# A change to a kernel

A Trainium2 kernel in Tile for eight cores. Each change is traced through the code before it is run; then its result is given, and at the end why.

## The inputs

From the reference program:

~~~python
D_MODEL = 2048
BATCH = 1
SEQ = 1024
DEPTH = 1
MEM_LEN = 256
EPS = 1e-6
Q_BLOCK = 128
NEG_BIG = 1e9
MLA_HEADS = 8
MLA_NOPE = 128
MLA_ROPE = 64
MLA_V = 128
MLA_Q_RANK = 512
MLA_KV_RANK = 512
ROPE_THETA = 10000.0
NSA_HEADS = 4
NSA_DK = 192
NSA_DV = 128
CMP_LEN = 32
CMP_STRIDE = 16
SLC_LEN = 64
SLC_TOPN = 16
WIN = 512
MEM_HEADS = 4
MEM_DH = 128
MLA_WIDTH = MLA_HEADS * MLA_V
NSA_WIDTH = NSA_HEADS * NSA_DV
MEM_WIDTH = MEM_HEADS * MEM_DH
MIX_WIDTH = MLA_WIDTH + NSA_WIDTH + MEM_WIDTH
IN_SPLITS = (
    MLA_Q_RANK, MLA_KV_RANK, MLA_ROPE, MLA_WIDTH,
    NSA_HEADS * NSA_DK, NSA_DK, NSA_DV, NSA_DK, NSA_DV,
    NSA_DK, NSA_DV, 3 * NSA_HEADS, NSA_WIDTH,
    MEM_WIDTH, MEM_WIDTH,
)
D_IN = sum(IN_SPLITS)
kernel_name = "hybrid_mla_nsa_memory_block"
_drawn_inputs = setup_float32
def setup_float32(seed: int = 0) -> dict:
    key = jax.random.key(0)
    ks = jax.random.split(key, 20)
    def nrm(k, shape, scale):
        return jax.random.normal(k, shape, jnp.float32) * scale
    def gain(k, shape):
        return 1.0 + 0.01 * jax.random.normal(k, shape, jnp.float32)
    return {
        "x": nrm(ks[0], (BATCH, SEQ, D_MODEL), 1.0),
        "mem": nrm(ks[1], (BATCH, MEM_LEN, D_MODEL), 1.0),
        "norm_g": gain(ks[2], (DEPTH, D_MODEL)),
        "w_in": nrm(ks[3], (DEPTH, D_MODEL, D_IN), D_MODEL ** -0.5),
        "q_norm_g": gain(ks[4], (DEPTH, MLA_Q_RANK)),
        "w_uq": nrm(ks[5], (DEPTH, MLA_Q_RANK, MLA_HEADS * (MLA_NOPE + MLA_ROPE)), MLA_Q_RANK ** -0.5),
        "kv_norm_g": gain(ks[6], (DEPTH, MLA_KV_RANK)),
        "w_ukv": nrm(ks[7], (DEPTH, MLA_KV_RANK, MLA_HEADS * (MLA_NOPE + MLA_V)), MLA_KV_RANK ** -0.5),
        "cmp_pe_k": nrm(ks[8], (DEPTH, CMP_LEN, NSA_DK), 0.02),
        "cmp_pe_v": nrm(ks[9], (DEPTH, CMP_LEN, NSA_DV), 0.02),
        "cmp_w1k": nrm(ks[10], (DEPTH, CMP_LEN * NSA_DK, NSA_DK), (CMP_LEN * NSA_DK) ** -0.5),
        "cmp_w2k": nrm(ks[11], (DEPTH, NSA_DK, NSA_DK), NSA_DK ** -0.5),
        "cmp_w1v": nrm(ks[12], (DEPTH, CMP_LEN * NSA_DV, NSA_DV), (CMP_LEN * NSA_DV) ** -0.5),
        "cmp_w2v": nrm(ks[13], (DEPTH, NSA_DV, NSA_DV), NSA_DV ** -0.5),
        "mem_norm_g": gain(ks[14], (DEPTH, D_MODEL)),
        "w_mem_kv": nrm(ks[15], (DEPTH, D_MODEL, 2 * MEM_WIDTH), D_MODEL ** -0.5),
        "w_out": nrm(ks[16], (DEPTH, MIX_WIDTH, D_MODEL), MIX_WIDTH ** -0.5),
        "final_norm_g": gain(ks[17], (D_MODEL,)),
    }
def setup_float32(seed=0):
    import zlib
    import numpy as np
    out = dict(_drawn_inputs(seed))
    spreads = {}
    factors = {'norm_g': 8.0,
     'q_norm_g': 8.0,
     'kv_norm_g': 8.0,
     'cmp_pe_k': 8.0,
     'cmp_pe_v': 64.0,
     'cmp_w1k': 4.211,
     'cmp_w2k': 4.26,
     'mem_norm_g': 8.0,
     'final_norm_g': 31.896}
    for name, (base, spread) in spreads.items():
        noise = np.random.default_rng([zlib.crc32(name.encode()), seed]).standard_normal(out[name].shape)
        drawn = base * np.exp(spread * noise) if base else spread * noise
        out[name] = __import__('jax').numpy.asarray(drawn.astype(out[name].dtype))
    for name, factor in factors.items():
        out[name] = (out[name] * factor).astype(out[name].dtype)
    return out
def setup_inputs():
    return {k: jnp.asarray(v).astype(jnp.bfloat16) for k, v in setup_float32(0).items()}
~~~

## The kernel

This version passes the check below. Parts that the changes do not touch are left out, as marked.

~~~python
import numpy as np
import ml_dtypes
from contextlib import ExitStack
import concourse.bass as bass
import concourse.tile as tile
from concourse import mybir
from concourse.kernels.custom_comms.mesh import (
    tile_mesh_allgather_device,
    tile_mesh_alltoall_device,
)
F32 = mybir.dt.float32
F16 = mybir.dt.float16
BF16 = mybir.dt.bfloat16
ACT = mybir.ActivationFunctionType
ALU = mybir.AluOpType
AX = mybir.AxisListType
NEG = -1e30
GROUPS = [list(range(8))]
ALL = ("core_a", "core_b", "hbm")
OFF_LORA, OFF_KR, OFF_ZMLA, OFF_QN, OFF_KV = 0, 1024, 1088, 2112, 2880
OFF_G, OFF_ZN, OFF_QM, OFF_ZM = 3840, 3852, 4364, 4876
def input_shard_spec():
    return {
        "x": (None, ALL, None),
        "mem": (None, ALL, None),
        "w_mem_kv": (None, None, ALL),
        "cmp_w1k": (None, ALL, None),
        "cmp_w1v": (None, ALL, None),
        "cmp_pe_k": (None, ALL, None),
        "cmp_pe_v": (None, ALL, None),
        "w_uq": (None, None, ALL),
        "w_ukv": (None, None, ALL),
    }
def _tables():
    i = np.arange(128)[:, None]
    msk = np.zeros((2, 128, 1024), np.float32)
    vld = np.zeros((2, 128, 4), np.float32)
    for par in range(2):
# ... lines 39 to 49 left out
    sl = 2.0 ** (-8.0 * np.arange(1, 5) / 4)
# ... lines 51 to 61 left out
        msk=msk.astype(bf), vld=vld, dmask=dmask.astype(bf), ali=ali.astype(np.float16),
        cs=cs.astype(np.float16), id16=np.eye(128, dtype=np.float16), idbf=np.eye(128).astype(bf),
    )
def kernel(tc, ins, outs):
    ET = mybir.EngineType
    with tc.manual_schedule(engines={ET.PE, ET.SP}):
        _body(tc, ins, outs)
def _body(tc, ins, outs):
    nc = tc.nc
    out = outs[0]
    PE, DVE, SC, PL, SP = nc.tensor, nc.vector, nc.scalar, nc.gpsimd, nc.sync
    T = {k: nc.inline_tensor(v, name=f"tab_{k}") for k, v in _tables().items()}
    pid = nc.partition_id()
    par = pid % 2
    hd = pid // 2
    wv = ins["w_in"][0].rearrange("(p k) c -> p k c", k=16)
    NS = 192.0 ** -0.5
    es = ExitStack()
    with es:
        cst = es.enter_context(tc.tile_pool(name="cst", bufs=1))
        wk = es.enter_context(tc.tile_pool(name="wk", bufs=2))
        psA = es.enter_context(tc.tile_pool(name="psA", bufs=2, space=bass.MemoryType.PSUM))
        psT = es.enter_context(tc.tile_pool(name="psT", bufs=2, space=bass.MemoryType.PSUM))
        psC = es.enter_context(tc.tile_pool(name="psC", bufs=2, space=bass.MemoryType.PSUM))
        def A():
            return psA.tile([128, 1024], F32, name="A", tag="A")
        def TF():
            return psT.tile([128, 512], F32, name="T", tag="T")
        def TT():
            return TF()[:].bitcast(F16)
        def C():
            return psC.tile([128, 512], F32, name="C", tag="C")
        xs = cst.tile([128, 2048], BF16, name="xs")
        for h in range(2):
            SP.dma_start(xs[:, h * 1024 : h * 1024 + 1024], ins["x"][0, :, h * 1024 : h * 1024 + 1024])
        id16 = cst.tile([128, 128], F16, name="id16")
        SC.dma_start(id16[:], T["id16"][:])
        gx = cst.tile([128, 16], BF16, name="gx")
        SC.dma_start(gx[:], ins["norm_g"][0].rearrange("(p k) -> p k", k=16))
        gm = cst.tile([128, 16], BF16, name="gm")
        SC.dma_start(gm[:], ins["mem_norm_g"][0].rearrange("(p k) -> p k", k=16))
        mhalf = cst.tile([128, 16], F32, name="mhalf")
        PL.memset(mhalf[:], -0.5)
        st1c = tc.tile_pool(name="st1", bufs=1, side="right")
        s1 = st1c.__enter__()
        atc = tc.tile_pool(name="at", bufs=1)
        at = atc.__enter__()
        e0c = tc.tile_pool(name="e0", bufs=1)
        e0 = e0c.__enter__()
        xT = s1.tile([128, 4, 8, 16, 32], F16, name="xT")
        memT = e0.tile([128, 8, 16, 32], F16, name="memT")
        xts = e0.tile([128, 4, 16, 32], F16, name="xts")
        mts = e0.tile([128, 16, 32], F16, name="mts")
        mt0 = e0.tile([128, 16, 32], F16, name="mt0")
        ms = e0.tile([32, 2048], BF16, name="ms")
        wA = e0.tile([128, 16, 128], BF16, name="wA")
        wB = e0.tile([128, 16, 128], BF16, name="wB")
        wC = s1.tile([128, 16, 128], BF16, name="wC")
        wD = s1.tile([128, 16, 256], BF16, name="wD")
        wE = s1.tile([128, 16, 128], BF16, name="wE")
        wF = s1.tile([128, 16, 128], BF16, name="wF")
        wG = s1.tile([128, 16, 128], BF16, name="wG")
        wmk = e0.tile([128, 16, 128], BF16, name="wmk")
# ... lines 125 to 132 left out
        SP.dma_start(wB[:, :, 64:128], wv[:, :, bass.ds(ob, 64)])
        SP.dma_start(wA[:], wv[:, :, bass.ds(pid * 128 + OFF_LORA, 128)])
        def load(dst, src, on):
            d = SP.dma_start(dst, src)
            tc.add_manual_dep(
                d.ins, on.ins.name,
                mybir.DependencyInfo(mybir.DependencyClass.Sync, mybir.DependencyReason.DATA),
                reason="keeps this load behind the exchange queued before it",
            )
        def rstd_diag(src, p, nm):
            j1 = e0.tile([128, 1024], BF16, name="j1", tag="j1", bufs=1)
            j2 = e0.tile([128, 1024], BF16, name="j2", tag="j2", bufs=1)
            sa = cst.tile([128, 1], F32, name=f"sa{nm}")
            sb = cst.tile([128, 1], F32, name=f"sb{nm}")
            DVE.scalar_tensor_tensor(j2[0:p, :], src[:, 0:1024], 1.0, src[:, 0:1024], ALU.mult, ALU.mult, accum_out=sb[0:p, :])
            SC.activation(j1[0:p, :], src[:, 1024:2048], ACT.Square, accum_out=sa[0:p, :])
            DVE.tensor_scalar(sa[0:p, :], sa[0:p, :], sb[0:p, :], 2048e-6, ALU.add, ALU.add)
            r = cst.tile([128, 1], F32, name=f"r{nm}")
            PL.tensor_tensor(r[0:p, :], sa[0:p, :], mhalf[0:p, 0:1], ALU.pow)
            dg = cst.tile([128, 128], F16, name=f"dg{nm}")
            DVE.tensor_scalar(dg[0:p, 0:p], id16[0:p, 0:p], r[0:p, :], 2048.0 ** 0.5, ALU.mult, ALU.mult)
            return dg
        gxf = cst.tile([128, 16], F32, name="gxf")
        gmf = cst.tile([128, 16], F32, name="gmf")
# ... lines 157 to 164 left out
        def ev_dve(q, k0, k1):
            DVE.tensor_tensor(
                xts[:, :, 4 * q + k0 : 4 * q + k1, :],
                px[q][:, k0 * 128 : k1 * 128].rearrange("p (k c i) -> p c k i", c=4, i=32),
                gxf[:, 4 * q + k0 : 4 * q + k1].unsqueeze(1).unsqueeze(3).to_broadcast([128, 4, k1 - k0, 32]),
                ALU.mult,
            )
        def ev_act(q, k):
            SC.activation(xts[:, :, 4 * q + k, :], px[q][:, k * 128 : k * 128 + 128].rearrange("p (c i) -> p c i", c=4), ACT.Copy, scale=gxf[:, 4 * q + k : 4 * q + k + 1])
# ... lines 174 to 180 left out
        with tc.collective(replica_groups=GROUPS, shared_outs=[xT[:]], sems=4, stream="x") as cc:
# ... lines 182 to 201 left out
        w1kA = at.tile([128, 4, 192], BF16, name="w1kA")
        w1kB = at.tile([128, 2, 192], BF16, name="w1kB")
        w1v = at.tile([128, 4, 128], BF16, name="w1v")
        w1k = ins["cmp_w1k"][0].rearrange("(l d) c -> d l c", d=192)
        peA = at.tile([128, 4], BF16, name="peA")
        peB = at.tile([128, 2], BF16, name="peB")
        peV = at.tile([128, 4], BF16, name="peV")
        pk = ins["cmp_pe_k"][0].rearrange("l d -> d l")
        w2k0 = at.tile([128, 192], BF16, name="w2k0")
        w2k1 = at.tile([128, 192], BF16, name="w2k1")
        w2v = at.tile([128, 128], BF16, name="w2v")
        PL.memset(w2k1[0:64, :], 0.0)
        msk = at.tile([128, 1024], BF16, name="msk")
        vld = at.tile([128, 4], F32, name="vld")
        dmask = at.tile([128, 128], BF16, name="dmask")
        idbf = at.tile([128, 128], BF16, name="idbf")
        cs = at.tile([128, 1024], F16, name="cs")
        ali = T["ali"]
        ksB = at.tile([65, 1024], F16, name="ksB")
        kwB = at.tile([65, 1024], F16, name="kwB")
        kcmB = at.tile([65, 128], F16, name="kcmB")
        wuq_r = at.tile([128, 4, 192], BF16, name="wuq_r")
        wukv_r = at.tile([128, 4, 256], BF16, name="wukv_r")
        gqk = at.tile([128, 8], BF16, name="gqk")
        q1n = at.tile([128, 512], F16, name="q1n")
        q2n = at.tile([65, 512], F16, name="q2n")
        g4 = at.tile([128, 512], F16, name="g4")
        qm = at.tile([128, 512], F16, name="qm")
        def early_loads(on):
            load(w1kA[:], w1k[0:128], on)
            load(w1kB[0:64], w1k[128:192, 0:2, :], on)
            load(w1kB[64:128], w1k[128:192, 2:4, :], on)
            load(w1v[:], ins["cmp_w1v"][0].rearrange("(l d) c -> d l c", d=128), on)
            load(peA[:], pk[0:128], on)
            load(peB[0:64], pk[128:192, 0:2], on)
            load(peB[64:128], pk[128:192, 2:4], on)
            load(peV[:], ins["cmp_pe_v"][0].rearrange("l d -> d l"), on)
        def late_loads(on):
            load(msk[:], T["msk"][:].rearrange("a p c -> p a c")[:, bass.ds(par, 1), :].rearrange("p a c -> p (a c)"), on)
            load(idbf[:], T["idbf"][:], on)
            load(vld[:], T["vld"][:].rearrange("a p c -> p a c")[:, bass.ds(par, 1), :].rearrange("p a c -> p (a c)"), on)
            load(ksB[64:65, :], ali[bass.ds(hd, 1), 0:1024], on)
            load(kwB[64:65, :], ali[bass.ds(hd, 1), 0:1024], on)
            load(kcmB[64:65, :], ali[bass.ds(hd, 1), 1024:1152], on)
            load(wuq_r[:], ins["w_uq"][0].rearrange("(k p) c -> p k c", p=128), on)
            load(wukv_r[:], ins["w_ukv"][0].rearrange("(k p) c -> p k c", p=128), on)
            load(gqk[:, 0:4], ins["q_norm_g"][0].rearrange("(k p) -> p k", p=128), on)
            load(gqk[:, 4:8], ins["kv_norm_g"][0].rearrange("(k p) -> p k", p=128), on)
            load(w2k0[:], ins["cmp_w2k"][0, 0:128, :], on)
            load(w2k1[64:128, :], ins["cmp_w2k"][0, 128:192, :], on)
            load(w2v[:], ins["cmp_w2v"][0], on)
            load(cs[:], T["cs"][:], on)
            load(wG[:], wv[:, :, bass.ds(hd * 128 + OFF_ZM, 128)], on)
            load(wE[:], wv[:, :, bass.ds(hd * 128 + OFF_ZN, 128)], on)
            load(wC[:], wv[:, :, bass.ds(pid * 128 + OFF_ZMLA, 128)], on)
            load(dmask[:], T["dmask"][:], on)
        lora = cst.tile([128, 1024], F16, name="lora")
        ssq_s = cst.tile([128, 8], F32, name="ssq_s")
        kvs = cst.tile([128, 1024], F16, name="kvs")
        sq = e0.tile([128, 1024], BF16, name="sq", tag="sq", bufs=1)
        ones = cst.tile([128, 1], BF16, name="ones")
        PL.memset(ones[:], 1.0)
        def nat(t, c):
            return t[:, 0:1024].rearrange("p (r c i) -> p r c i", c=2, i=64)[:, :, c, :]
        def proj(w, c):
            ps = C()
            first = None
            if isinstance(c, int):
                for q in range(2):
                    for k in range(16):
                        i = PE.matmul(ps[:, q * 256 : q * 256 + 256], w[:, k, :], xT[:, 2 * c + q, :, k, :], start=(k == 0), stop=(k == 15))
                        first = first or i
            else:
                for k in range(16):
                    i = PE.matmul(ps[:], w[:, k, :], xT[:, bass.ds(par * 2, 2), :, k, :].rearrange("p q r i -> p r q i"), start=(k == 0), stop=(k == 15))
                    first = first or i
            return ps, first
        def nat(t, c):
            return t[:, 0:1024].rearrange("p (r c q i) -> p c r q i", c=2, q=2, i=32)[:, c]
        def psv(c):
            return c[:].rearrange("p (q r i) -> p r q i", q=2, i=32)
        c, t0 = proj(wB, 0)
        early_loads(t0)
        DVE.tensor_copy(nat(kvs, 0), psv(c))
        c, t1 = proj(wB, 1)
        PL.memset(wD[:, :, 192:256], 0.0)
# ... lines 288 to 291 left out
        kv_all = cst.tile([128, 8, 1024], F16, name="kv_all")
        tile_mesh_allgather_device(tc, kv_all[:], kvs[:], "R p f -> S p R f", replica_groups=GROUPS, stream="kv")
        c, t2 = proj(wA, 0)
        DVE.tensor_copy(nat(lora, 0), psv(c))
        SC.activation(nat(sq, 0), psv(c), ACT.Square)
        DVE.tensor_tensor(mts[:], mt0[:], gmf[:].unsqueeze(2).to_broadcast([128, 16, 32]), ALU.mult)
        tile_mesh_allgather_device(tc, memT[:].rearrange("p r k i -> p r (k i)"), mts[:].rearrange("p k i -> p (k i)"), "R p f -> S p R f", replica_groups=GROUPS, stream="m")
        c, t3 = proj(wA, 1)
        load(wF[:], wv[:, :, bass.ds(hd * 128 + OFF_QM, 128)], t3)
        load(wmk[:], ins["w_mem_kv"][0].rearrange("(p k) c -> p k c", k=16), t3)
        DVE.tensor_copy(nat(lora, 1), psv(c))
        SC.activation(nat(sq, 1), psv(c), ACT.Square)
        kvf = kv_all[:].rearrange("p r f -> p (r f)")
        kcB = at.tile([128, 1040], F16, name="kcB")
# ... lines 306 to 310 left out
        def add_pe(src, pe, n, nm):
            t = at.tile([128, n, 64], F16, name=f"cp{nm}")
            DVE.tensor_tensor(
                t[:, :, 0:63],
                src.rearrange("p (n l) -> p l n", l=16)[:, 0:n, :],
                pe.unsqueeze(2).to_broadcast([128, n, 63]),
                ALU.add,
            )
            return t
        cpA = add_pe(kvf[:, bass.ds(pid * 4, 1008)], peA[:], 4, "A")
        cpB = add_pe(kcB[:, bass.ds(pid * 4, 1008)], peB[:], 2, "B")
        cpV = add_pe(kvf[:, bass.ds(pid * 4 + 1024, 1008)], peV[:], 4, "V")
        c, t4 = proj(wD[:, :, 0:128], par)
        DVE.tensor_scalar(q1n[:], c[:], NS, None, ALU.mult)
# ... lines 325 to 328 left out
        lora_all = cst.tile([128, 8, 1024], F16, name="lora_all")
        ssq_all = cst.tile([128, 8, 8], F32, name="ssq_all")
        with tc.collective(replica_groups=GROUPS, shared_outs=[lora_all[:], ssq_all[:]], sems=2, stream="lo") as cc:
# ... lines 332 to 335 left out
        c, t5 = proj(wD[:, :, 128:256], par)
# ... lines 337 to 339 left out
        late_loads(t5)
        c = C()
        for m in range(3):
            if m < 2:
                mm = [(w1kA[:, l, 64 * m : 64 * m + 128], cpA[:, l, 0:63]) for l in range(4)]
                mm += [(w1kB[:, l, 64 * m : 64 * m + 128], cpB[:, l, 0:63]) for l in range(2)]
            else:
                mm = [(w1v[:, l, :], cpV[:, l, 0:63]) for l in range(4)]
            for i, (lh, rh) in enumerate(mm):
                PE.matmul(c[:, 64 * m : 64 * m + 63], lh, rh, start=(i == 0), stop=(i == len(mm) - 1))
        hp = at.tile([128, 192], F16, name="hp")
        PL.memset(hp[:], 0.0)
        DVE.tensor_copy(
            hp[:].rearrange("p (m n) -> p m n", n=64)[:, :, 0:63],
            c[:, 0:192].rearrange("p (m n) -> p m n", n=64)[:, :, 0:63],
        )
        hp_all = at.tile([128, 8, 192], F16, name="hp_all")
        tile_mesh_allgather_device(tc, hp_all[:], hp[:], "R p f -> S p R f", replica_groups=GROUPS, stream="cm")
# ... lines 358 to 362 left out
        kmv = cst.tile([128, 256], F16, name="kmv")
        SC.copy(kmv[:], c[:, 0:256])
        e0c.__exit__(None, None, None)
        at2c = tc.tile_pool(name="at2", bufs=1)
        at2 = at2c.__enter__()
        kmv_all = at2.tile([128, 8, 256], F16, name="kmv_all")
# ... lines 369 to 372 left out
        gate = at.tile([128, 4, 3], F32, name="gate")
# ... lines 374 to 377 left out
        def v_nat(src, nm):
            t = TT()
            for b in range(8):
                PE.transpose(t[:, b * 128 : (b + 1) * 128], src[:, b * 128 : (b + 1) * 128], id16[:])
            v = at2.tile([128, 8, 128], F16, name=nm)
            DVE.tensor_copy(v[:].rearrange("p a b -> p (a b)"), t[:])
            return v
        vs = v_nat(kv_all[:, 3, :], "vs")
        vw = v_nat(kv_all[:, 5, :], "vw")
        km = at.tile([128, 256], F16, name="km")
        DVE.tensor_copy(km[:], kmv_all[:, bass.ds(hd, 1), :].rearrange("p a f -> p (a f)"))
        vmT = at.tile([128, 256], F16, name="vmT")
        DVE.tensor_copy(vmT[:], kmv_all[:, bass.ds(hd + 4, 1), :].rearrange("p a f -> p (a f)"))
        t = TT()
        for b in range(2):
            PE.transpose(t[:, b * 128 : (b + 1) * 128], vmT[:, b * 128 : (b + 1) * 128], id16[:])
        vm = at.tile([128, 2, 128], F16, name="vm")
        SC.copy(vm[:].rearrange("p a b -> p (a b)"), t[:, 0:256])
        kcmA = at.tile([128, 128], F16, name="kcmA")
        vcm = at.tile([128, 128], F16, name="vcm")
        def finish_compression():
            hs = at.tile([128, 3, 64], F32, name="hs")
            DVE.reduce_sum(hs[:].rearrange("p m n -> p (m n)"), hp_all[:].rearrange("p r f -> p f r"), axis=AX.X)
            th = at.tile([128, 3, 64], F32, name="hth")
            SC.activation(th[:], hs[:], ACT.Tanh, scale=0.5)
            h = at.tile([128, 3, 128], F16, name="hk")
            PL.memset(h[:], 0.0)
            DVE.scalar_tensor_tensor(h[:, :, 0:63], th[:, :, 0:63], 1.0, hs[:, :, 0:63], ALU.add, ALU.mult)
            c = C()
            PE.matmul(c[:, 0:128], w2k0[:, 0:128], h[:, 0, :], start=True, stop=False)
            PE.matmul(c[:, 0:128], w2k1[:, 0:128], h[:, 1, :], start=False, stop=True)
            PE.matmul(c[:, 128:256], w2k0[:, 64:192], h[:, 0, :], start=True, stop=False)
            PE.matmul(c[:, 128:256], w2k1[:, 64:192], h[:, 1, :], start=False, stop=True)
            PE.matmul(c[:, 256:384], h[:, 2, :], w2v[:], start=True, stop=True)
            DVE.tensor_scalar(kcmA[:], c[:, 0:128], 0.5, None, ALU.mult)
            DVE.tensor_scalar(kcmB[0:64, :], c[64:128, 128:256], 0.5, None, ALU.mult)
            DVE.tensor_scalar(vcm[:], c[:, 256:384], 0.5, None, ALU.mult)
        z_mla = cst.tile([128, 1024], F16, name="z_mla")
        u_n = at2.tile([128, 512], F16, name="u_n")
        u_m = at2.tile([128, 512], F16, name="u_m")
        def f_z(w, dst, sel):
            def go():
                ps, _ = proj(w, sel)
                th = wk.tile([128, 512], F32, name="th", tag="th")
                SC.activation(th[:], ps[:], ACT.Tanh, scale=0.5)
                if isinstance(sel, int):
                    for q in range(2):
                        DVE.scalar_tensor_tensor(
                            dst[:].rearrange("p (r c i) -> p c r i", c=4, i=32)[:, 2 * sel + q],
                            th[:, q * 256 : q * 256 + 256].rearrange("p (r i) -> p r i", i=32), 1.0,
                            ps[:, q * 256 : q * 256 + 256].rearrange("p (r i) -> p r i", i=32),
                            ALU.add, ALU.mult,
                        )
                else:
                    DVE.scalar_tensor_tensor(dst[:], th[:], 1.0, ps[:], ALU.add, ALU.mult)
            return go
        q1 = at2.tile([128, 1024], F16, name="q1")
        q2 = at2.tile([65, 1024], F16, name="q2")
        k1 = at2.tile([128, 1024], F16, name="k1")
        k2 = at2.tile([65, 1024], F16, name="k2")
        v = at2.tile([128, 8, 128], F16, name="v")
        PL.memset(q2[64:65, :], 0.0)
        PL.memset(k2[64:65, :], 0.0)
        fr = at.tile([128, 16], F32, name="fr")
        Fb = [at2.tile([128, 1024], F16, name=f"Fb{i}") for i in range(2)]
        csq = at2.tile([128, 1024], F16, name="csq")
        def rope(dst, t):
            t2 = wk.tile([64, 512], F32, name="t2", tag="t2")
            SC.copy(t2[:], t[64:128, :])
            DVE.tensor_tensor(dst, t[0:64, :], t2[:], ALU.add)
        def f_kr():
            krt = at2.tile([128, 1024], F16, name="krt")
            SC.copy(krt[0:64, :], kv_all[64:128, 7, :])
            DVE.tensor_copy(krt[64:96, :], kv_all[96:128, 7, :])
            DVE.tensor_copy(krt[96:128, :], kv_all[64:96, 7, :])
            for hf in range(2):
                sl = slice(hf * 512, hf * 512 + 512)
                t = wk.tile([128, 512], F32, name="th", tag="th")
                DVE.tensor_tensor(t[:], krt[:, sl], cs[:, sl], ALU.mult)
                rope(k2[0:64, sl], t)
        fr16 = at.tile([128, 16], F16, name="fr16")
        gqkf = at.tile([128, 8], F32, name="gqkf")
        wuq = at.tile([128, 4, 256], F16, name="wuq")
        wukv = at.tile([128, 4, 256], F16, name="wukv")
        def f_wmla():
            DVE.tensor_copy(gqkf[:], gqk[:])
            for k in range(4):
                g = gqkf[:, k : k + 1]
                DVE.tensor_scalar(wuq[:, k, 0:192], wuq_r[:, k, :], g, None, ALU.mult)
                DVE.tensor_scalar(wuq[:, k, 192:224], wuq_r[:, k, 160:192], g, None, ALU.mult)
                DVE.tensor_scalar(wuq[:, k, 224:256], wuq_r[:, k, 128:160], g, None, ALU.mult)
                DVE.tensor_scalar(wukv[:, k, :], wukv_r[:, k, :], gqkf[:, 4 + k : 5 + k], None, ALU.mult)
        def f_stats():
            fs = at.tile([128, 16], F32, name="fs")
            st = ssq_all[:]
            for i in range(2):
                DVE.reduce_sum(fs[:, 8 * i : 8 * i + 8], st[:, 4 * i : 4 * i + 4, :].rearrange("p r b -> p b r"), axis=AX.X)
            DVE.tensor_scalar(fs[:], fs[:], 1.0 / 512, 1e-6, ALU.mult, ALU.add)
            PL.tensor_tensor(fr[:], fs[:], mhalf[:], ALU.pow)
            DVE.tensor_copy(fr16[:], fr[:])
        def f_F(i):
            def go():
                for hf in range(2):
                    c = C()
                    for b in range(4):
                        bb = 8 * i + 4 * hf + b
                        PE.matmul(c[:, b * 128 : (b + 1) * 128], fr16[:, bb : bb + 1].to_broadcast([128, 128]), id16[:], start=True, stop=True)
                    SC.copy(Fb[i][:, hf * 512 : hf * 512 + 512], c[:])
                if i == 0:
                    DVE.scalar_tensor_tensor(csq[:], cs[:], NS, Fb[0][:], ALU.mult, ALU.mult)
            return go
        def lin(w, k0, c0, sl):
            c = C()
            for k in range(4):
                PE.matmul(c[:], w[:, k, c0 : c0 + 128], lora_all[:, k0 + k, sl], start=(k == 0), stop=(k == 3))
            return c
        def f_q1(hf):
            def go():
                sl = slice(hf * 512, hf * 512 + 512)
                c = lin(wuq, 0, 0, sl)
                DVE.scalar_tensor_tensor(q1[:, sl], c[:], NS, Fb[0][:, sl], ALU.mult, ALU.mult)
            return go
        def f_q2(hf):
            def go():
                sl = slice(hf * 512, hf * 512 + 512)
                c = lin(wuq, 0, 128, sl)
                t = wk.tile([128, 512], F32, name="th", tag="th")
                DVE.tensor_tensor(t[:], c[:], csq[:, sl], ALU.mult)
                rope(q2[0:64, sl], t)
            return go
        def f_k1(hf):
            def go():
                sl = slice(hf * 512, hf * 512 + 512)
                c = lin(wukv, 4, 0, sl)
                DVE.tensor_tensor(k1[:, sl], c[:], Fb[1][:, sl], ALU.mult)
            return go
        def f_v(hf):
            def go():
                c = C()
                for b in range(4):
                    for k in range(4):
                        PE.matmul(c[:, b * 128 : (b + 1) * 128], lora_all[:, 4 + k, hf * 512 + b * 128 : hf * 512 + (b + 1) * 128], wukv[:, k, 128:256], start=(k == 0), stop=(k == 3))
                for b in range(4):
                    SC.activation(v[:, hf * 4 + b, :], c[:, b * 128 : (b + 1) * 128], ACT.Copy, scale=fr[:, 8 + hf * 4 + b : 9 + hf * 4 + b])
            return go
        o1 = at2.tile([128, 2, 8, 64], F16, name="o1")
        o2 = at2.tile([128, 8, 128], F16, name="o2")
        bal = {"d": 0.0, "a": 0.0}
        class Part:
            def __init__(s, pairs, n, masks, gate, vals, tgt):
                s.pairs, s.n, s.masks, s.gate, s.vals, s.tgt = pairs, n, masks, gate, vals, tgt
        class Target:
            def __init__(s, nparts, write):
                s.left, s.write, s.ps = nparts, write, None
                s.first = True
        class Unit:
            def __init__(s, parts):
                s.parts = parts
            def S(s):
                a = A()
                s.P = wk.tile([128, 1024], F16, name="P", tag="P", bufs=3)
                off = 0
                for p in s.parts:
                    p.off = off
                    off += p.n
                    c0 = p.off
                    while c0 < p.off + p.n:
                        c1 = min(p.off + p.n, (c0 // 512 + 1) * 512)
                        r0, r1 = c0 - p.off, c1 - p.off
                        ms = [(max(m, r0), min(m + mk.shape[1], r1), m, mk) for m, mk in p.masks if m < r1 and m + mk.shape[1] > r0]
                        for i, (lh, rh) in enumerate(p.pairs):
                            PE.matmul(a[:, c0:c1], lh, rh[:, r0:r1], start=(i == 0), stop=(i == len(p.pairs) - 1 and not ms))
                        for i, (b0, b1, m, mk) in enumerate(ms):
                            PE.matmul(a[:, p.off + b0 : p.off + b1], idbf[:], mk[:, b0 - m : b1 - m], start=False, stop=(i == len(ms) - 1))
                        c0 = c1
                for p in s.parts:
                    sl = slice(p.off, p.off + p.n)
                    m = wk.tile([128, 1], F32, name="m", tag="m", bufs=8)
                    p.sm = wk.tile([128, 1], F32, name="sm", tag="sm", bufs=12)
                    DVE.reduce_max(m[:], a[:, sl], axis=AX.X, negate=True)
                    SC.activation(s.P[:, sl], a[:, sl], ACT.Exp, bias=m[:], accum_out=p.sm[:])
                    bal["d"] += 0.1 + p.n / 960
                    bal["a"] += 0.2 + p.n / 1200
            def D(s):
                for p in s.parts:
                    r = wk.tile([128, 1], F32, name="rc", tag="rc", bufs=8)
                    DVE.tensor_scalar(p.sm[:], p.sm[:], 1e-20, None, ALU.add)
                    DVE.reciprocal(r[:], p.sm[:])
                    p.dg = wk.tile([128, 128], F16, name="dg", tag="dg", bufs=8)
                    if p.gate is None:
                        DVE.tensor_scalar(p.dg[:], id16[:], r[:], None, ALU.mult)
                    else:
                        DVE.tensor_scalar(p.dg[:], id16[:], r[:], p.gate, ALU.mult, ALU.mult)
                    bal["d"] += 0.3
            def X(s):
                s.pt = wk.tile([128, 1024], F16, name="pt", tag="pt", bufs=3)
# ... lines 574 to 586 left out
            def V(s):
                for p in s.parts:
# ... lines 589 to 592 left out
                    for b in range(nb):
                        last = tg.left == 1 and b == nb - 1
                        PE.matmul(tg.ps[:, 0:128], p.vals[b], s.pt[:, p.off + b * 128 : p.off + (b + 1) * 128], start=tg.first, stop=last)
                        tg.first = False
                    tg.left -= 1
                    if tg.left == 0:
                        tg.write(tg.ps)
                        bal["d"] += 0.2
        def w_o1(t, j, u):
            def go(ps):
                DVE.scalar_tensor_tensor(
                    o1[:, t, 2 * j : 2 * j + 2, :],
                    ps[:, 0:128].rearrange("p (a b) -> p a b", a=2), 0.5,
                    u[:, j * 128 : (j + 1) * 128].rearrange("p (a b) -> p a b", a=2),
                    ALU.mult, ALU.mult,
                )
            return go
        def w_o2(b):
            def go(ps):
                DVE.scalar_tensor_tensor(o2[:, b, :], ps[:, 0:128], 0.5, z_mla[:, b * 128 : (b + 1) * 128], ALU.mult, ALU.mult)
            return go
        units = []
        for j in range(4):
# ... lines 616 to 620 left out
            tn, tm = Target(3, w_o1(0, j, u_n)), Target(1, w_o1(1, j, u_m))
# ... lines 622 to 624 left out
            cmp_ = Part([(qa, kcmA[:]), (qb, kcmB[:])], 128, [(0, msk[:, 512 + 128 * j : 640 + 128 * j])], gate[:, j, 0:1], [vcm[:]], tn)
            mem_ = Part([(qm[:, j * 128 : (j + 1) * 128], km[:])], 256, [], None, [vm[:, 0, :], vm[:, 1, :]], tm)
            if j == 0:
                groups = [[slc, win, mem_], [cmp_]]
            elif j < 3:
                groups = [[slc, mem_], [win, cmp_]]
            else:
                groups = [[mem_], [slc], [win, cmp_]]
            units += [Unit(g) for g in groups]
# ... lines 634 to 637 left out
        fill = {i: [] for i in range(len(units) + 3)}
        fill[0] = [f_kr, f_wmla, f_stats, f_F(0), finish_compression]
        fill[1] = [f_q1(0), f_q2(0)]
        fill[2] = [f_z(wG, u_m, par)]
        fill[3] = [f_z(wE, u_n, par)]
        fill[4] = [f_F(1), f_k1(0), f_q1(1)]
        fill[5] = [f_z(wC, z_mla, 0)]
        fill[6] = [f_z(wC, z_mla, 1)]
        fill[7] = [f_v(0), f_k1(1), f_q2(1)]
        fill[8] = [f_v(1)]
        w_out = None
        r1 = cst.tile([128, 2, 8, 64], F16, name="r1")
        r2 = cst.tile([128, 8, 128], F16, name="r2")
        N = len(units)
        for i in range(N + 3):
# ... lines 653 to 658 left out
            if i == 6:
                st1c.__exit__(None, None, None)
                wop = es.enter_context(tc.tile_pool(name="wop", bufs=1, side="right"))
                w_out = wop.tile([128, 16, 2048], BF16, name="w_out")
# ... lines 663 to 675 left out
        fin = es.enter_context(tc.tile_pool(name="fin", bufs=1, reuse_waits="tile"))
        gf = fin.tile([128, 2048], BF16, name="gf")
        SP.dma_start(gf[:], ins["final_norm_g"][:].partition_broadcast(128))
        ps = [A(), A()]
        r1v = r1[:].rearrange("p t (h a) i -> p t h (a i)", a=2)
        y = fin.tile([128, 2048], F32, name="y")
        yg = fin.tile([128, 2048], F32, name="yg")
        yo = fin.tile([128, 2048], BF16, name="yo")
        ssy = fin.tile([128, 4], F32, name="ssy")
        def omm(kc, lh, n, start, stop):
            PE.matmul(ps[n // 2][:, (n % 2) * 512 : (n % 2) * 512 + 512], lh, w_out[:, kc, n * 512 : (n + 1) * 512], start=start, stop=stop)
        for i, (kc, lh) in enumerate([(8 + h, r1v[:, 0, h]) for h in range(4)] + [(12 + h, r1v[:, 1, h]) for h in range(4)]):
            for n in range(4):
                omm(kc, lh, n, i == 0, False)
        for n in range(4):
# ... lines 691 to 694 left out
            jk = wk.tile([128, 512], BF16, name="jk", tag="jk")
            SC.activation(jk[:], y[:, sl], ACT.Square, accum_out=ssy[:, n : n + 1])
            (PL if n < 3 else DVE).tensor_tensor(yg[:, sl], y[:, sl], gf[:, sl], ALU.mult)
        st = fin.tile([128, 1], F32, name="st")
        DVE.reduce_sum(st[:], ssy[:], axis=AX.X)
        DVE.tensor_scalar(st[:], st[:], 1.0 / 2048, 1e-6, ALU.mult, ALU.add)
        ry = fin.tile([128, 1], F32, name="ry")
# ... lines 702 to 704 left out
        every = fin.tile([128, 8, 2048], BF16, name="every")
        tile_mesh_allgather_device(tc, every[:], yo[:], "R p f -> S p R f", replica_groups=GROUPS, stream="f")
        for R in range(8):
            SP.dma_start(out[0, R * 128 : R * 128 + 128, :], every[:, R, :])
~~~

## The check

Each version is built for the chip and then run in the instruction-level simulator with its race detector on. The run must end, and the outputs must be finite and agree with the reference within bounds. A version can fail by a data race, a semaphore race, a deadlock, NaN or inf, wrong values, a read of memory that it has not written, or a refusal by the build. The simulator fills memory that was never written with NaN and refuses most reads of bytes that still belong to an earlier tile. Tile gives a tile its slot at its first write; tiles of one tag take their slots in the order in which the code first writes them, while other ready work may be reordered; a deadlock over slots is found when the kernel is built.

## Change 1, to the kernel above

~~~diff
--- before.py
+++ after.py
@@ -87,6 +87,10 @@
             return psA.tile([128, 1024], F32, name="A", tag="A")
         def TF():
             return psT.tile([128, 512], F32, name="T", tag="T")
+        def CT():
+            flip[0] ^= 1
+            return TF() if flip[0] else C()
+        flip = [0]
         def TT():
             return TF()[:].bitcast(F16)
         def C():
@@ -132,13 +136,14 @@
         SP.dma_start(wB[:, :, 0:64], wv[:, :, bass.ds(oa, 64)])
         SP.dma_start(wB[:, :, 64:128], wv[:, :, bass.ds(ob, 64)])
         SP.dma_start(wA[:], wv[:, :, bass.ds(pid * 128 + OFF_LORA, 128)])
+        def after(i, on):
+            tc.add_manual_dep(
+                i.ins, on.ins.name,
+                mybir.DependencyInfo(mybir.DependencyClass.Sync, mybir.DependencyReason.DATA),
+                reason="keeps the transfer this starts behind the exchange queued before it",
+            )
         def load(dst, src, on):
-            d = SP.dma_start(dst, src)
-            tc.add_manual_dep(
-                d.ins, on.ins.name,
-                mybir.DependencyInfo(mybir.DependencyClass.Sync, mybir.DependencyReason.DATA),
-                reason="keeps this load behind the exchange queued before it",
-            )
+            after(SP.dma_start(dst, src), on)
         def rstd_diag(src, p, nm):
             j1 = e0.tile([128, 1024], BF16, name="j1", tag="j1", bufs=1)
             j2 = e0.tile([128, 1024], BF16, name="j2", tag="j2", bufs=1)
@@ -227,7 +232,12 @@
         q2n = at.tile([65, 512], F16, name="q2n")
         g4 = at.tile([128, 512], F16, name="g4")
         qm = at.tile([128, 512], F16, name="qm")
-        def early_loads(on):
+        def loads_a(on):
+            load(wuq_r[:], ins["w_uq"][0].rearrange("(k p) c -> p k c", p=128), on)
+            load(wukv_r[:], ins["w_ukv"][0].rearrange("(k p) c -> p k c", p=128), on)
+            load(gqk[:, 0:4], ins["q_norm_g"][0].rearrange("(k p) -> p k", p=128), on)
+            load(gqk[:, 4:8], ins["kv_norm_g"][0].rearrange("(k p) -> p k", p=128), on)
+        def loads_b(on):
             load(w1kA[:], w1k[0:128], on)
             load(w1kB[0:64], w1k[128:192, 0:2, :], on)
             load(w1kB[64:128], w1k[128:192, 2:4, :], on)
@@ -236,17 +246,13 @@
             load(peB[0:64], pk[128:192, 0:2], on)
             load(peB[64:128], pk[128:192, 2:4], on)
             load(peV[:], ins["cmp_pe_v"][0].rearrange("l d -> d l"), on)
-        def late_loads(on):
             load(msk[:], T["msk"][:].rearrange("a p c -> p a c")[:, bass.ds(par, 1), :].rearrange("p a c -> p (a c)"), on)
             load(idbf[:], T["idbf"][:], on)
             load(vld[:], T["vld"][:].rearrange("a p c -> p a c")[:, bass.ds(par, 1), :].rearrange("p a c -> p (a c)"), on)
             load(ksB[64:65, :], ali[bass.ds(hd, 1), 0:1024], on)
             load(kwB[64:65, :], ali[bass.ds(hd, 1), 0:1024], on)
             load(kcmB[64:65, :], ali[bass.ds(hd, 1), 1024:1152], on)
-            load(wuq_r[:], ins["w_uq"][0].rearrange("(k p) c -> p k c", p=128), on)
-            load(wukv_r[:], ins["w_ukv"][0].rearrange("(k p) c -> p k c", p=128), on)
-            load(gqk[:, 0:4], ins["q_norm_g"][0].rearrange("(k p) -> p k", p=128), on)
-            load(gqk[:, 4:8], ins["kv_norm_g"][0].rearrange("(k p) -> p k", p=128), on)
+        def loads_c(on):
             load(w2k0[:], ins["cmp_w2k"][0, 0:128, :], on)
             load(w2k1[64:128, :], ins["cmp_w2k"][0, 128:192, :], on)
             load(w2v[:], ins["cmp_w2v"][0], on)
@@ -263,8 +269,9 @@
         PL.memset(ones[:], 1.0)
         def nat(t, c):
             return t[:, 0:1024].rearrange("p (r c i) -> p r c i", c=2, i=64)[:, :, c, :]
+        early = [True]
         def proj(w, c):
-            ps = C()
+            ps = (CT if early[0] else C)()
             first = None
             if isinstance(c, int):
                 for q in range(2):
@@ -281,7 +288,6 @@
         def psv(c):
             return c[:].rearrange("p (q r i) -> p r q i", q=2, i=32)
         c, t0 = proj(wB, 0)
-        early_loads(t0)
         DVE.tensor_copy(nat(kvs, 0), psv(c))
         c, t1 = proj(wB, 1)
         PL.memset(wD[:, :, 192:256], 0.0)
@@ -292,13 +298,15 @@
         kv_all = cst.tile([128, 8, 1024], F16, name="kv_all")
         tile_mesh_allgather_device(tc, kv_all[:], kvs[:], "R p f -> S p R f", replica_groups=GROUPS, stream="kv")
         c, t2 = proj(wA, 0)
-        DVE.tensor_copy(nat(lora, 0), psv(c))
+        ev = DVE.tensor_copy(nat(lora, 0), psv(c))
         SC.activation(nat(sq, 0), psv(c), ACT.Square)
-        DVE.tensor_tensor(mts[:], mt0[:], gmf[:].unsqueeze(2).to_broadcast([128, 16, 32]), ALU.mult)
+        mi = DVE.tensor_tensor(mts[:], mt0[:], gmf[:].unsqueeze(2).to_broadcast([128, 16, 32]), ALU.mult)
+        after(mi, ev)
         tile_mesh_allgather_device(tc, memT[:].rearrange("p r k i -> p r (k i)"), mts[:].rearrange("p k i -> p (k i)"), "R p f -> S p R f", replica_groups=GROUPS, stream="m")
         c, t3 = proj(wA, 1)
         load(wF[:], wv[:, :, bass.ds(hd * 128 + OFF_QM, 128)], t3)
         load(wmk[:], ins["w_mem_kv"][0].rearrange("(p k) c -> p k c", k=16), t3)
+        loads_a(t3)
         DVE.tensor_copy(nat(lora, 1), psv(c))
         SC.activation(nat(sq, 1), psv(c), ACT.Square)
         kvf = kv_all[:].rearrange("p r f -> p (r f)")
@@ -321,6 +329,7 @@
         cpB = add_pe(kcB[:, bass.ds(pid * 4, 1008)], peB[:], 2, "B")
         cpV = add_pe(kvf[:, bass.ds(pid * 4 + 1024, 1008)], peV[:], 4, "V")
         c, t4 = proj(wD[:, :, 0:128], par)
+        loads_b(t4)
         DVE.tensor_scalar(q1n[:], c[:], NS, None, ALU.mult)
         c = C()
         for j in range(8):
@@ -337,24 +346,7 @@
         PL.memset(q2n[64:65, :], 1.0)
         DVE.tensor_scalar(q2n[0:64, :], c[0:64, :], NS, None, ALU.mult)
         SC.copy(g4[:], c[:])
-        late_loads(t5)
-        c = C()
-        for m in range(3):
-            if m < 2:
-                mm = [(w1kA[:, l, 64 * m : 64 * m + 128], cpA[:, l, 0:63]) for l in range(4)]
-                mm += [(w1kB[:, l, 64 * m : 64 * m + 128], cpB[:, l, 0:63]) for l in range(2)]
-            else:
-                mm = [(w1v[:, l, :], cpV[:, l, 0:63]) for l in range(4)]
-            for i, (lh, rh) in enumerate(mm):
-                PE.matmul(c[:, 64 * m : 64 * m + 63], lh, rh, start=(i == 0), stop=(i == len(mm) - 1))
-        hp = at.tile([128, 192], F16, name="hp")
-        PL.memset(hp[:], 0.0)
-        DVE.tensor_copy(
-            hp[:].rearrange("p (m n) -> p m n", n=64)[:, :, 0:63],
-            c[:, 0:192].rearrange("p (m n) -> p m n", n=64)[:, :, 0:63],
-        )
-        hp_all = at.tile([128, 8, 192], F16, name="hp_all")
-        tile_mesh_allgather_device(tc, hp_all[:], hp[:], "R p f -> S p R f", replica_groups=GROUPS, stream="cm")
+        loads_c(t5)
         c, _ = proj(wF, par)
         DVE.tensor_scalar(qm[:], c[:], 128.0 ** -0.5, None, ALU.mult)
         c = C()
@@ -385,14 +377,33 @@
         vs = v_nat(kv_all[:, 3, :], "vs")
         vw = v_nat(kv_all[:, 5, :], "vw")
         km = at.tile([128, 256], F16, name="km")
-        DVE.tensor_copy(km[:], kmv_all[:, bass.ds(hd, 1), :].rearrange("p a f -> p (a f)"))
         vmT = at.tile([128, 256], F16, name="vmT")
-        DVE.tensor_copy(vmT[:], kmv_all[:, bass.ds(hd + 4, 1), :].rearrange("p a f -> p (a f)"))
-        t = TT()
-        for b in range(2):
-            PE.transpose(t[:, b * 128 : (b + 1) * 128], vmT[:, b * 128 : (b + 1) * 128], id16[:])
         vm = at.tile([128, 2, 128], F16, name="vm")
-        SC.copy(vm[:].rearrange("p a b -> p (a b)"), t[:, 0:256])
+        def mem_kv():
+            DVE.tensor_copy(km[:], kmv_all[:, bass.ds(hd, 1), :].rearrange("p a f -> p (a f)"))
+            DVE.tensor_copy(vmT[:], kmv_all[:, bass.ds(hd + 4, 1), :].rearrange("p a f -> p (a f)"))
+            t = TT()
+            for b in range(2):
+                PE.transpose(t[:, b * 128 : (b + 1) * 128], vmT[:, b * 128 : (b + 1) * 128], id16[:])
+            SC.copy(vm[:].rearrange("p a b -> p (a b)"), t[:, 0:256])
+        hp = at.tile([128, 192], F16, name="hp")
+        hp_all = at.tile([128, 8, 192], F16, name="hp_all")
+        PL.memset(hp[:], 0.0)
+        def partial_compression():
+            c = C()
+            for m in range(3):
+                if m < 2:
+                    mm = [(w1kA[:, l, 64 * m : 64 * m + 128], cpA[:, l, 0:63]) for l in range(4)]
+                    mm += [(w1kB[:, l, 64 * m : 64 * m + 128], cpB[:, l, 0:63]) for l in range(2)]
+                else:
+                    mm = [(w1v[:, l, :], cpV[:, l, 0:63]) for l in range(4)]
+                for i, (lh, rh) in enumerate(mm):
+                    PE.matmul(c[:, 64 * m : 64 * m + 63], lh, rh, start=(i == 0), stop=(i == len(mm) - 1))
+            DVE.tensor_copy(
+                hp[:].rearrange("p (m n) -> p m n", n=64)[:, :, 0:63],
+                c[:, 0:192].rearrange("p (m n) -> p m n", n=64)[:, :, 0:63],
+            )
+            tile_mesh_allgather_device(tc, hp_all[:], hp[:], "R p f -> S p R f", replica_groups=GROUPS, stream="cm")
         kcmA = at.tile([128, 128], F16, name="kcmA")
         vcm = at.tile([128, 128], F16, name="vcm")
         def finish_compression():
@@ -478,7 +489,7 @@
         def f_F(i):
             def go():
                 for hf in range(2):
-                    c = C()
+                    c = CT()
                     for b in range(4):
                         bb = 8 * i + 4 * hf + b
                         PE.matmul(c[:, b * 128 : (b + 1) * 128], fr16[:, bb : bb + 1].to_broadcast([128, 128]), id16[:], start=True, stop=True)
@@ -487,7 +498,7 @@
                     DVE.scalar_tensor_tensor(csq[:], cs[:], NS, Fb[0][:], ALU.mult, ALU.mult)
             return go
         def lin(w, k0, c0, sl):
-            c = C()
+            c = CT()
             for k in range(4):
                 PE.matmul(c[:], w[:, k, c0 : c0 + 128], lora_all[:, k0 + k, sl], start=(k == 0), stop=(k == 3))
             return c
@@ -513,7 +524,7 @@
             return go
         def f_v(hf):
             def go():
-                c = C()
+                c = CT()
                 for b in range(4):
                     for k in range(4):
                         PE.matmul(c[:, b * 128 : (b + 1) * 128], lora_all[:, 4 + k, hf * 512 + b * 128 : hf * 512 + (b + 1) * 128], wukv[:, k, 128:256], start=(k == 0), stop=(k == 3))
@@ -524,12 +535,13 @@
         o2 = at2.tile([128, 8, 128], F16, name="o2")
         bal = {"d": 0.0, "a": 0.0}
         class Part:
-            def __init__(s, pairs, n, masks, gate, vals, tgt):
-                s.pairs, s.n, s.masks, s.gate, s.vals, s.tgt = pairs, n, masks, gate, vals, tgt
+            def __init__(s, pairs, n, masks, gate, vals, tgt, col=0):
+                s.pairs, s.n, s.masks, s.gate, s.vals, s.tgt, s.col = pairs, n, masks, gate, vals, tgt, col
         class Target:
-            def __init__(s, nparts, write):
-                s.left, s.write, s.ps = nparts, write, None
-                s.first = True
+            def __init__(s, nparts, write, cols=1):
+                s.left = [nparts] * cols
+                s.seen = [False] * cols
+                s.write, s.ps = write, None
         class Unit:
             def __init__(s, parts):
                 s.parts = parts
@@ -591,60 +603,66 @@
                         tg.ps = C()
                     nb = p.n // 128
                     for b in range(nb):
-                        last = tg.left == 1 and b == nb - 1
-                        PE.matmul(tg.ps[:, 0:128], p.vals[b], s.pt[:, p.off + b * 128 : p.off + (b + 1) * 128], start=tg.first, stop=last)
-                        tg.first = False
-                    tg.left -= 1
-                    if tg.left == 0:
+                        last = tg.left[p.col] == 1 and b == nb - 1
+                        PE.matmul(
+                            tg.ps[:, p.col * 128 : p.col * 128 + 128], p.vals[b], s.pt[:, p.off + b * 128 : p.off + (b + 1) * 128],
+                            start=not tg.seen[p.col], stop=last,
+                        )
+                        tg.seen[p.col] = True
+                    tg.left[p.col] -= 1
+                    if not any(tg.left):
                         tg.write(tg.ps)
                         bal["d"] += 0.2
-        def w_o1(t, j, u):
+        o1a = at2.tile([128, 512], F16, name="o1a")
+        def w_sw(j):
             def go(ps):
-                DVE.scalar_tensor_tensor(
-                    o1[:, t, 2 * j : 2 * j + 2, :],
-                    ps[:, 0:128].rearrange("p (a b) -> p a b", a=2), 0.5,
-                    u[:, j * 128 : (j + 1) * 128].rearrange("p (a b) -> p a b", a=2),
-                    ALU.mult, ALU.mult,
-                )
+                sl = slice(j * 128, (j + 1) * 128)
+                DVE.scalar_tensor_tensor(o1a[:, sl], ps[:, 0:128], 0.5, u_n[:, sl], ALU.mult, ALU.mult)
             return go
+        def w_cmp(ps):
+            t = wk.tile([128, 512], F16, name="oc", tag="oc", bufs=1)
+            DVE.scalar_tensor_tensor(t[:], ps[:], 0.5, u_n[:], ALU.mult, ALU.mult)
+            DVE.tensor_tensor(o1[:, 0].rearrange("p s i -> p (s i)"), t[:], o1a[:], ALU.add)
+        def w_mem(ps):
+            DVE.scalar_tensor_tensor(o1[:, 1].rearrange("p s i -> p (s i)"), ps[:], 0.5, u_m[:], ALU.mult, ALU.mult)
         def w_o2(b):
             def go(ps):
                 DVE.scalar_tensor_tensor(o2[:, b, :], ps[:, 0:128], 0.5, z_mla[:, b * 128 : (b + 1) * 128], ALU.mult, ALU.mult)
             return go
         units = []
+        t_cmp, t_mem = Target(1, w_cmp, 4), Target(1, w_mem, 4)
+        cmps, mems = [], []
         for j in range(4):
             qa = q1n[:, j * 128 : (j + 1) * 128]
             qb = q2n[:, j * 128 : (j + 1) * 128]
             nk = (2 * j + 2) * 128
             lo = max(0, 2 * j - 4) * 128
             nw = nk - lo
-            tn, tm = Target(3, w_o1(0, j, u_n)), Target(1, w_o1(1, j, u_m))
+            tn = Target(2, w_sw(j))
             mks = [(nw - 256, msk[:, 0:256])] + ([(0, msk[:, 256:512])] if j >= 2 else [])
             slc = Part([(qa, ksA), (qb, ksB[:])], nk, [(nk - 256, msk[:, 0:256])], gate[:, j, 1:2], [vs[:, b, :] for b in range(8)], tn)
             win = Part([(qa, kwA[:, lo:nk]), (qb, kwB[:, lo:nk])], nw, mks, gate[:, j, 2:3], [vw[:, lo // 128 + b, :] for b in range(nw // 128)], tn)
-            cmp_ = Part([(qa, kcmA[:]), (qb, kcmB[:])], 128, [(0, msk[:, 512 + 128 * j : 640 + 128 * j])], gate[:, j, 0:1], [vcm[:]], tn)
-            mem_ = Part([(qm[:, j * 128 : (j + 1) * 128], km[:])], 256, [], None, [vm[:, 0, :], vm[:, 1, :]], tm)
-            if j == 0:
-                groups = [[slc, win, mem_], [cmp_]]
-            elif j < 3:
-                groups = [[slc, mem_], [win, cmp_]]
-            else:
-                groups = [[mem_], [slc], [win, cmp_]]
-            units += [Unit(g) for g in groups]
+            cmps.append(Part([(qa, kcmA[:]), (qb, kcmB[:])], 128, [(0, msk[:, 512 + 128 * j : 640 + 128 * j])], gate[:, j, 0:1], [vcm[:]], t_cmp, j))
+            mems.append(Part([(qm[:, j * 128 : (j + 1) * 128], km[:])], 256, [], None, [vm[:, 0, :], vm[:, 1, :]], t_mem, j))
+            units += [Unit([slc, win])] if j < 2 else [Unit([slc]), Unit([win])]
+        units += [Unit(mems), Unit(cmps)]
         n_nsa = len(units)
         for b in range(8):
             n = (b + 1) * 128
             units.append(Unit([Part([(q1[:, b * 128 : n], k1[:]), (q2[:, b * 128 : n], k2[:])], n, [(n - 128, dmask[:])], None, [v[:, i, :] for i in range(8)], Target(1, w_o2(b)))]))
         fill = {i: [] for i in range(len(units) + 3)}
-        fill[0] = [f_kr, f_wmla, f_stats, f_F(0), finish_compression]
-        fill[1] = [f_q1(0), f_q2(0)]
-        fill[2] = [f_z(wG, u_m, par)]
-        fill[3] = [f_z(wE, u_n, par)]
-        fill[4] = [f_F(1), f_k1(0), f_q1(1)]
-        fill[5] = [f_z(wC, z_mla, 0)]
-        fill[6] = [f_z(wC, z_mla, 1)]
-        fill[7] = [f_v(0), f_k1(1), f_q2(1)]
-        fill[8] = [f_v(1)]
+        f_kr()
+        f_wmla()
+        f_stats()
+        partial_compression()
+        for f in (f_F(0), f_F(1), f_q1(0), f_q2(0), f_k1(0), f_v(0), f_q1(1), f_q2(1), f_k1(1), f_v(1)):
+            f()
+        early[0] = False
+        fill[0] = [mem_kv]
+        fill[1] = [finish_compression, f_z(wG, u_m, par)]
+        fill[2] = [f_z(wE, u_n, par)]
+        fill[3] = [f_z(wC, z_mla, 0)]
+        fill[4] = [f_z(wC, z_mla, 1)]
         w_out = None
         r1 = cst.tile([128, 2, 8, 64], F16, name="r1")
         r2 = cst.tile([128, 8, 128], F16, name="r2")
@@ -656,7 +674,7 @@
                 units[i].S()
             for f in fill.get(i, []):
                 f()
-            if i == 6:
+            if i == 4:
                 st1c.__exit__(None, None, None)
                 wop = es.enter_context(tc.tile_pool(name="wop", bufs=1, side="right"))
                 w_out = wop.tile([128, 16, 2048], BF16, name="w_out")
~~~

### Trace

1. The diff, hunk by hunk.
   - `CT()`/`flip`: alternates PSUM tags T and C.
   - `after`/`load`: the manual dependency is factored out.
   - Loads regrouped: `loads_a` (w_uq, w_ukv, gqk), `loads_b` (w1k, w1v, peA/peB/peV, msk, idbf, vld, the ali rows), `loads_c` (w2, cs, wG, wE, wC, dmask).
   - `proj` takes `CT` while `early[0]` holds.
   - `early_loads(t0)` is removed.
   - `mts` gains a dependency on the `lora` copy; `loads_a(t3)` is added.
   - `loads_b(t4)` is added after `proj(wD[:, :, 0:128], par)`.
   - `late_loads(t5)` becomes `loads_c(t5)`; the compression block leaves that place.
   - `mem_kv` and `partial_compression` become functions; `hp`, `hp_all` are declared later.
   - `f_F`, `lin`, `f_v` use `CT`.
   - `Part.col`, per-column `Target`, new `o1a` and tag `oc`, new unit list, new fills, `st1c` exit at i == 4.

2. `CT` and its names. `C` is defined after `CT`, and `flip` after it too, but the first call is in `proj(wB, 0)`, later than both. PSUM stays at psA 2x2 banks, psT 2, psC 2, which is 8. Both tags give [128, 512] F32, one bank, so a 512-column output fits either. This closes.

3. The manual dependency of `mi` on `ev`. Both are DVE instructions and `ev` is written earlier. `ev` needs only `proj(wA, 0)` and `lora`; nothing in it reads `mts` or `memT`. No cycle forms.

4. Regrouped weights. `wuq_r`, `wukv_r`, `gqk` are loaded by `loads_a(t3)` and first read in `f_wmla()`, called after `v_nat`. `cs` is loaded by `loads_c(t5)` and first read in `f_kr()`, later. `w2k0`, `w2k1`, `w2v` are read in `finish_compression` at `fill[1]`. `wG`, `wE`, `wC` are read at fills 1 to 4. `w1kA`, `w1kB`, `w1v` come from `loads_b(t4)` and are read in `partial_compression()`, also later. All these follow their loads.

5. The position-embedding tiles in the same group. Who writes `peA`, `peB`, `peV` before their first read? The loads are `load(peA[:], pk[0:128], on)`, `load(peB[0:64], ...)`, `load(peB[64:128], ...)` and `load(peV[:], ...)`. They stood in `early_loads`, called as `early_loads(t0)` right after the first projection. The diff removes that call and puts these lines in `loads_b`.
   The only call of it is `loads_b(t4)`, after `c, t4 = proj(wD[:, :, 0:128], par)`. Just above that stand
   `cpA = add_pe(kvf[:, bass.ds(pid * 4, 1008)], peA[:], 4, "A")`, then `cpB` with `peB[:]`, then `cpV` with `peV[:]`.
   `add_pe` is not deferred: its body issues `DVE.tensor_tensor(t[:, :, 0:63], ..., pe.unsqueeze(2).to_broadcast([128, n, 63]), ALU.add)` when called.
   So in program order the reads of 4, 2 and 4 columns precede the DMAs that write those columns.

6. Can dependency tracking turn this round? Dependencies follow the order of the code: for `cpA` there is no earlier writer of `peA` to wait for, and the later DMA is a write after a read, so it must stay behind the add. `loads_b` is further tied to `t4` through `after`, which can only delay it. No reordering of ready work may put the DMA first.
   Could another printed line write the bytes? `PL.memset` touches `w2k1`, `hp`, `wD` and others, never a pe tile. Left-out lines around there cannot be quoted, but the diff adds no pe load to them, and the printed loads are the ones the earlier version had for these names.
   A tile gets its slot at its first write, so at `cpA` the tile has no written bytes of its own. The finding is a read of memory never written, on every core and every schedule.

7. Remaining places: units. j = 0 gives [slc 256, win 256], j = 1 gives 512 + 512 = 1024, j = 2 gives 768 and 768, j = 3 gives 1024 and 768. Then mems is 4 x 256 = 1024 and cmps 4 x 128 = 512. All fit `A()` and `P`. `n_nsa` is 8, N is 16. Uses of `n_nsa` are in left-out lines.

8. Per-column targets in one bank. Does a `start` for column 1 spoil column 0? In mems, column 0 runs b = 0 with start and b = 1 without, finishing before column 1 starts; its bits are then cleared but its data stays, as the Trainium skill's PSUM page says of `first_mm`. Cmps have one matmul per column. A `tn` keeps only column 0, its slc before its win, in a bank of its own. `left` falls from [1,1,1,1] to zeros at the fourth part, where the write happens once. Sound.

9. Outputs. `o1a` columns j*128 are written by the four `w_sw` before `w_cmp` (unit 7) reads all 512. `o1[:, 0]` as (s i) is 8 x 64 = 512, and columns 128j match rows 2j, 2j+1 of the former layout. `u_n` is written at `fill[2]`; unit 0 now needs it, as it formerly needed `u_m`, also from `fill[2]`. `kcmA` and `vcm` come at `fill[1]`, used by unit 7; `km` and `vm` at `fill[0]`, used by unit 6.

10. Pool exit. `xT` and `wC` are last read by `f_z(wC, z_mla, 1)` in `fill[4]`, which is issued before the exit test at i == 4.

11. Space. `o1a` and `oc` add 1024 bytes each. The printed tiles, small ones rounded to 32 bytes, give cst 49152, wk 26496, at 36672, at2 33792, and w_out 65536: 211648 against about 208 KiB. It fits by about 1,200 bytes on the printed lines; left-out tiles could narrow that, so a refusal for space stays possible but unshown.

12. Weighing. Step 5 is certain on every schedule: `add_pe` consumes `peA`, `peB`, `peV` ahead of the only loads that fill them. Space in step 11 is only possible. If the read were executed, the filled NaN would run through `cpA`, `hp` and the compressed keys, but the unwritten read itself comes first. The forecast is a failure by reading tiles that were never written.

Verdict before the run: it reads memory that it has not written, or goes out of bounds (chance of passing: 3 in 100).

### Result

The version read memory that it had not written, or went out of bounds.

~~~text
concourse.bass_interp.WorkerFailure: Worker process crashed during simulation: 3 (exit code 1)
Worker 3 raised RuntimeError: Attempt to read data for sbuf tensor peA_324 (id: 42) accessed memory that's uninitialized
~~~

## Trying a fix

Step 5 found this: core 3 stops at `peA_324`, whose `load` in `loads_b(t4)` follows the `add_pe` call that reads it. `peB` and `peV` share the slip. The repair must write all three first; `loads_a(t3)` stands above those adds and leaves the compression late.

~~~diff
--- before.py
+++ after.py
@@ -234,4 +234,8 @@
         qm = at.tile([128, 512], F16, name="qm")
         def loads_a(on):
+            load(peA[:], pk[0:128], on)
+            load(peB[0:64], pk[128:192, 0:2], on)
+            load(peB[64:128], pk[128:192, 2:4], on)
+            load(peV[:], ins["cmp_pe_v"][0].rearrange("l d -> d l"), on)
             load(wuq_r[:], ins["w_uq"][0].rearrange("(k p) c -> p k c", p=128), on)
             load(wukv_r[:], ins["w_ukv"][0].rearrange("(k p) c -> p k c", p=128), on)
@@ -243,8 +247,4 @@
             load(w1kB[64:128], w1k[128:192, 2:4, :], on)
             load(w1v[:], ins["cmp_w1v"][0].rearrange("(l d) c -> d l c", d=128), on)
-            load(peA[:], pk[0:128], on)
-            load(peB[0:64], pk[128:192, 0:2], on)
-            load(peB[64:128], pk[128:192, 2:4], on)
-            load(peV[:], ins["cmp_pe_v"][0].rearrange("l d -> d l"), on)
             load(msk[:], T["msk"][:].rearrange("a p c -> p a c")[:, bass.ds(par, 1), :].rearrange("p a c -> p (a c)"), on)
             load(idbf[:], T["idbf"][:], on)
~~~

All four loads now precede the three `add_pe` calls, so each add waits for its columns. They hang on `t3`, a matmul independent of those adds, so no cycle appears, and no tile is added. The failing version was built and simulated, which speaks against a space refusal. What remains is a fault hidden later, in the moved `cm` gather, the new units or the left-out loop lines; the printed lines show none. Chance of passing: 80 in 100.

The patched version passed the check.

The pass confirms the order of `peA`, `peB` and `peV` before their adds; the patched version was not run on a chip. It cures the fault and gives up little: four small loads are tied to `t3` instead of `t4`, while the compression stays late. Loading them behind `t0`, as before the change, should also serve (not run with this change). "core 3" is loose: the message names `Worker 3`.

## Why change 1 failed

Dependencies follow code order, by the code and Tile's tracking: a read gets no wait for a DMA written after it. Before the change, `early_loads(t0)` ran ahead of the adds. A chip would be harmed as well (not run): the program orders each add before its load, so leftover SBUF bytes would enter `cpA`, `cpB`, `cpV` and the compressed keys and values.

The trace in hindsight. The forecast was right, by the real cause. Step 5 decided it, and step 6 showed that dependency order cannot put the load first; both hold. Step 6 rested partly on left-out lines in ruling out another writer; the message settles that for `peA`. Step 11, with 211648 bytes of about 208 KiB and a margin of about 1,200 on the printed lines, left space open; the patched version keeps the same tiles and is built, so that doubt is closed. The new targets, columns and pool exit of steps 8 to 10 also stand in the patched version, which passes.

To carry over. When a change moves a group of loads later or splits it, find each consumer of every loaded tile and check that it is still issued after the load in code order: a helper that issues at its call does not move just because the matmuls using its result were deferred.
